# A change to a kernel

A Trainium2 kernel in raw Bass. Each change is traced through the code before it is run; then its result is given, and at the end why.

## The inputs

From the reference program:

~~~python
D_MODEL = 1024
BATCH = 1
SEQ = 512
DEPTH = 2
N_A_LAYERS = DEPTH // 2
N_B_LAYERS = DEPTH - N_A_LAYERS
HEAD_DIM = 64
SB_HEADS = D_MODEL // HEAD_DIM
NSA_HEADS = D_MODEL // HEAD_DIM
NSA_KV_GROUPS = 4
NSA_HPG = NSA_HEADS // NSA_KV_GROUPS
CMP_LEN = 32
CMP_STRIDE = 16
CMP_HIDDEN = 256
SEL_LEN = 64
SEL_TOPK = 16
WINDOW = 512
D_FF = 4 * D_MODEL
ROPE_THETA = 500000.0
ROT_DIM = HEAD_DIM // 4
Q_BLOCK = 128
NORM_EPS = 1e-5
NEG = -1e30
FORCED_SCORE = 1e6
DEPTH_2 = 1
MIX_WIDTH = D_MODEL
SWA_Q_HEADS = 8
SWA_KV_HEADS = 2
SWA_GROUP = SWA_Q_HEADS // SWA_KV_HEADS
WINDOW_2 = 128
BLOCK = 128
DIFF_HEADS = 4
DIFF_VDIM = 2 * HEAD_DIM
SWA_Q_COLS = SWA_Q_HEADS * HEAD_DIM
SWA_KV_COLS = SWA_KV_HEADS * HEAD_DIM
DIFF_QK_COLS = DIFF_HEADS * 2 * HEAD_DIM
DIFF_V_COLS = DIFF_HEADS * DIFF_VDIM
IN_COLS = SWA_Q_COLS + 2 * SWA_KV_COLS + 2 * DIFF_QK_COLS + DIFF_V_COLS
SWA_OUT = SWA_Q_HEADS * HEAD_DIM
DIFF_OUT = DIFF_HEADS * DIFF_VDIM
MEM_LEN = 256
CROSS_HEADS = 4
def setup_inputs(seed=0):
    out = dict(first_inputs(seed))
    for name, value in second_inputs(seed + 1).items():
        if name != "x":
            out[name + "_2"] = value
    return out
def setup_inputs(seed=0):
    import zlib
    import numpy as np
    out = dict(_drawn_inputs(seed))
    spreads = {}
    factors = {'kv_norm': 8.0,
     'nsa_gate_b': 4.53,
     'g_mix_2': 4.641,
     'sinks_2': 8.0,
     'lambda_q1_2': 6.379,
     'lambda_k1_2': 4.569,
     'lambda_k2_2': 4.039,
     'g_diff_2': 5.433,
     'g_cross_2': 8.0,
     'g_mem_2': 8.0,
     'g_mlp_2': 10.011,
     'g_final_2': 8.33}
    for name, (base, spread) in spreads.items():
        noise = np.random.default_rng([zlib.crc32(name.encode()), seed]).standard_normal(out[name].shape)
        drawn = base * np.exp(spread * noise) if base else spread * noise
        out[name] = __import__('jax').numpy.asarray(drawn.astype(out[name].dtype))
    for name, factor in factors.items():
        out[name] = (out[name] * factor).astype(out[name].dtype)
    return out
~~~

## The kernel

This version passes the check below. Parts that the changes do not touch are left out, as marked.

~~~python
import concourse.bass as bass
from concourse import mybir
from concourse.alu_op_type import AluOpType as ALU
from contextlib import ExitStack
import numpy as np
F32 = mybir.dt.float32
F32R = mybir.dt.float32r
I32 = mybir.dt.int32
ACT = mybir.ActivationFunctionType
AXL = mybir.AxisListType
P = 128
S = 512
D = 1024
KT = D // P
QT = S // P
MEM = 256
HD = 64
BLK = 256
# ... lines 19 to 46 left out
def build_program(nc, dram, out):
    b = FIRST
    with ExitStack() as ctx:
# ... lines 50 to 57 left out
        def sem(name):
            return ctx.enter_context(nc.semaphore(name))
        KB = 1024
        x = place("x_res", [P, KT, S])
        HOFF = base[0]
        h_hi = place("h_hi", [P, KT, S], F32R)
        h_lo = place("h_lo", [P, KT, S], F32R)
        w_raw = place("w_raw", [P, 2, KT, BLK])
        w_hi = place("w_hi", [P, 2, KT, BLK], F32R)
        w_lo = place("w_lo", [P, 2, KT, BLK], F32R)
# ... lines 68 to 70 left out
        AOFF = base[0]
# ... lines 72 to 76 left out
        v_kv = place("v_kv", [P, QT, S])
        k_cmp = place("k_cmp", [P, 4, 2, NCP])
        v_cmp = place("v_cmp", [P, 4, HD])
# ... lines 80 to 86 left out
        ident = place("ident", [P, P])
# ... lines 88 to 95 left out
        w2c = place("w2c", [P, 2, 2, HD])
# ... lines 97 to 106 left out
        lamw = place("lamw", [P, 4, HD], at=AOFF + 32 * KB)
        lams = place("lams", [P, 8], at=AOFF + 34 * KB)
        lamp = place("lamp", [P, HD], at=AOFF + 35 * KB)
        assert base[0] <= nc.sbuf_usable_end, (base[0], nc.sbuf_usable_end)
        sb_qk = place("sb_qk", [P, 16, S], at=AOFF)
        v_sb = place("v_sb", [P, QT, 2 * S], at=AOFF + 32 * KB)
        step_raw = place("step_raw", [P, KT, S], at=OOFF + 16 * KB)
        left = place("left", [P, 3, 2, 5 * P], at=HOFF)
        leftT = place("leftT", [P, 2, 2, 5 * P], at=HOFF + 15 * KB)
        scaled_rows = place("scaled_rows", [P, 2, S], at=NOFF)
        tok_raw = place("tok_raw", [P, 4, 4, BLK], at=AOFF)
        tok_lo = place("tok_lo", [P, 4, 4, BLK], F32R, at=AOFF)
        tok_hi = place("tok_hi", [P, 4, 4, BLK], F32R, at=AOFF + 16 * KB)
# ... lines 120 to 123 left out
        first_product = place("first_product", [P, BLK], at=XOFF)
# ... lines 125 to 134 left out
        n_probsT = place("n_probsT", [P, 2, 2, 5 * P], at=HOFF + 20 * KB)
        cmpT = place("cmpT", [P, 2, S], at=NOFF + KB)
        cstat = place("cstat", [P, 4, 16], at=NOFF)
        cpre, cwork, cexpb = (place("c" + n, [P, 2 * BLK], at=OOFF + 2 * i * KB) for i, n in enumerate(("pre", "work", "expb")))
        cact = place("cact", [P, 2, 4 * NCMP], at=OOFF + 6 * KB)
        cval = place("cval", [P, 2, 4, 4, NCP], at=OOFF + 16 * KB)
        gates_T = place("gates_T", [HD, S], at=OOFF + 20 * KB)
# ... lines 142 to 148 left out
        va = place("va", [P, QT, P], at=AOFF + 26 * KB)
# ... lines 150 to 155 left out
        f_probsT = place("f_probsT", [P, 2, 2, S], at=HOFF + 20 * KB)
        d_sq = place("d_sq", [P, S], at=XOFF)
        f_min, f_nm, f_sink, f_sum, f_rcp = (place("f_" + n, [P, 4, 2, 2], at=XOFF + (4 + i) * KB)
                                             for i, n in enumerate(("min", "nm", "sink", "sum", "rcp")))
# ... lines 160 to 177 left out
        ps = ctx.enter_context(nc.psum_tensor("ps", [P, 8, S], F32))
        flat = ps[:, :, :].rearrange("p a b -> p (a b)")
        raw_landed = [sem("raw_landed0"), sem("raw_landed1")]
        hi_ready, split_ready = sem("hi_ready"), sem("split_ready")
        tile_done, tile_free = sem("tile_done"), sem("tile_free")
        x_landed = [sem("x_landed%d" % i) for i in range(4)]
        w_landed = [sem("w_landed%d" % i) for i in range(3)]
        wf_hi, wf_lo, sums_landed = sem("wf_hi"), sem("wf_lo"), sem("sums_landed")
        first_landed, const_landed, mem_landed, pos_landed = sem("first_landed"), sem("const_landed"), sem("mem_landed"), sem("pos_landed")
        out_stored, shifted, dup_k, dup_a = sem("out_stored"), sem("shifted"), sem("dup_k"), sem("dup_a")
        sq_ready, acc_ready, sum_done = sem("sq_ready"), sem("acc_ready"), sem("sum_done")
        std_ready, rstd_ready = sem("std_ready"), sem("rstd_ready")
        mem_hi, mem_split, mem_squared, mem_added, final1_ready = (sem(n) for n in (
            "mem_hi", "mem_split", "mem_squared", "mem_added", "final1_ready"))
        rstd_copied, xg_ready, xp_ready = (sem(n) for n in ("rstd_copied", "xg_ready", "xp_ready"))
        hhi_ready, h_ready, xn_ready = sem("hhi_ready"), sem("h_ready"), sem("xn_ready")
        hid_y, hid_hi, hid_ready, hid_scaled = sem("hid_y"), sem("hid_hi"), sem("hid_ready"), sem("hid_scaled")
        tok_made, tok_gained, tok_high, tok_ready = sem("tok_made"), sem("tok_gained"), sem("tok_high"), sem("tok_ready")
        sums_made, sums_high, plain_high, plain_ready = sem("sums_made"), sem("sums_high"), sem("plain_high"), sem("plain_ready")
        product_done, product_copied, product_added = sem("product_done"), sem("product_copied"), sem("product_added")
        warm_ready = sem("warm_ready")
        late_done, late_free = sem("late_done"), sem("late_free")
        k_mask, k_s, k_left, k_scan, k_scaled, k_step, k_shi, k_slo, k_t, k_c, k_pv, k_hi, k_lo = (sem("k_" + n) for n in (
            "mask", "s", "left", "scan", "scaled", "step", "shi", "slo", "t", "c", "pv", "hi", "lo"))
        inputs_high, inputs_low = sem("inputs_high"), sem("inputs_low")
        c_s, c_mx, c_nm, c_p, c_rc, c_pn, c_t, c_c0, c_c1, c_pv, c_ohi, c_olo = (sem("x_" + n) for n in (
            "s", "mx", "nm", "p", "rc", "pn", "t", "c0", "c1", "pv", "ohi", "olo"))
        n_s, n_mx, n_nm, n_p, n_rc, n_pn, n_pv, n_ohi, n_olo = (sem("n_" + n) for n in (
            "s", "mx", "nm", "p", "rc", "pn", "pv", "ohi", "olo"))
        n_t, n_c0, n_c1 = sem("n_t"), sem("n_c0"), sem("n_c1")
        b_added, b_hi, b_split, half_ready, cgel, cexp, ccmp, ccmp_done = (sem("c_" + n) for n in (
            "add", "bhi", "bsplit", "half", "gel", "exp", "cmp", "done"))
        cturned = sem("c_turned")
        part_high, part_ready, gates_turned = sem("part_high"), sem("part_ready"), sem("gates_turned")
        t_swapped, t_sines, t_cosines, t_turned = sem("t_swapped"), sem("t_sines"), sem("t_cosines"), sem("t_turned")
        gsum, g_ready, lam_s, lam_e, consts_ready = sem("gsum"), sem("g_ready"), sem("lam_s"), sem("lam_e"), sem("consts_ready")
        trig_v, trig_a = sem("trig_v"), sem("trig_a")
        r_swapped, r_sines, r_cosines, r_turned = sem("r_swapped"), sem("r_sines"), sem("r_cosines"), sem("r_turned")
        f_s, f_mx, f_low, f_bias, f_snk, f_p, f_den, f_rc, f_scaled, f_a, f_t, f_c0, f_c1, f_pv, f_hi, f_lo = (sem("f_" + n) for n in (
            "s", "mx", "low", "bias", "snk", "p", "den", "rc", "scaled", "a", "t", "c0", "c1", "pv", "hi", "lo"))
        va_turned, va_ready = sem("va_turned"), sem("va_ready")
        d_od, d_squared, d_summed, d_log, d_rstd, d_scaled, d_turned, d_hi, d_lo = (sem("d_" + n) for n in (
            "od", "squared", "summed", "log", "rstd", "scaled", "turned", "hi", "lo"))
# ... lines 221 to 225 left out
        def span(start, n):
            return bass.ds(start, n) if not isinstance(start, int) else slice(start, start + n)
# ... lines 228 to 230 left out
        g_of = lambda name: gain[:, GAINS.index(name), :]
# ... lines 232 to 243 left out
        for i, k in enumerate(NORMS.values()):
# ... lines 245 to 257 left out
        def scalar_tile(act, name, t, squares=True, splits=True, final=None):
# ... lines 259 to 264 left out
                act.wait_ge(tile_free, 4 + 2 * k["first"] + t + 1)
# ... lines 266 to 268 left out
            for p, (src, n, g, into) in enumerate(k["squares"] if squares else []):
# ... lines 270 to 273 left out
        def vector_tile(dve, name, t, squares=True, splits=True):
            k = NORMS[name]
            m = len(k["splits"])
            for p, (src, n, g, hi, lo) in enumerate(k["splits"] if splits else []):
# ... lines 278 to 284 left out
            for p, (src, n, g, into) in enumerate(k["squares"] if squares else []):
# ... lines 286 to 370 left out
        def tensor_idle(pe, rows, n):
            for _ in range(n):
                pe.matmul(ps[:, IDLE_BANK, :], rows[:, 0:P], rows, start=True, stop=True)
# ... lines 374 to 392 left out
        def pool_final(pool):
            for n, t in enumerate(POOL_TILES):
# ... lines 395 to 400 left out
        def vector_place(dve, name, root, first=0, n=KT):
# ... lines 402 to 416 left out
        def gained_parts(blk):
            g = g_of("kv" if blk < GATE else "mix1")
            if blk in VALUES:
                k0 = 4 * VALUES.index(blk)
                return [(S * k, S, g[:, k0 + k:k0 + k + 1]) for k in range(4)]
            return [(BLK * k, HD if blk == GATE else BLK, g[:, k:k + 1]) for k in range(KT)]
# ... lines 423 to 426 left out
        def scalar_split(act, blk, par, half):
            act.wait_ge(raw_landed[par], 16 * half + 16)
            wait(act, tile_done, 2 * blk - 2)
            if is_gained(blk):
                parts = gained_parts(blk)
                for i, (at, n, g) in enumerate(parts):
# ... lines 433 to 438 left out
        def vector_split(dve, blk, par):
            if is_gained(blk):
                parts = gained_parts(blk)
                dve.wait_ge(part_high, GAINED.index(blk) + 1)
                for i, (at, n, g) in enumerate(parts):
# ... lines 444 to 498 left out
        def tensor_block_T(pe, blk, par, r_hi, r_lo, n, ready=None, tiles=(0, 1), root=None, order=tuple(range(KT)), last=None, inner=None,
                           midway=None, late=0):
            if is_gained(blk):
                pe.wait_ge(part_ready, GAINED.index(blk) + 1)
# ... lines 503 to 548 left out
        def tensor_wide(pe, blk, half, a_hi, a_lo, banks, inner=None, free_at=None):
# ... lines 550 to 552 left out
            if is_gained(blk):
                pe.wait_ge(part_ready, GAINED.index(blk) + 1)
# ... lines 555 to 579 left out
        def tensor_linear_T(pe, first, n, r_hi, r_lo, tokens=S, ready=None, root=None, between=None, order=tuple(range(KT)), last=None, late=0):
# ... lines 581 to 587 left out
        def tensor_linear_N(pe, first, n, plan, between=None):
# ... lines 589 to 598 left out
        def scalar_linear(act, first, n, root=None, between=None):
# ... lines 600 to 605 left out
        def vector_linear(dve, first, n, evacuate, root=None, between=None):
# ... lines 607 to 675 left out
        def tensor_mlp(pe, m, name):
# ... lines 677 to 720 left out
            def late_output(slot):
# ... lines 722 to 726 left out
                for i, (t, c) in enumerate(LATE[slot]):
# ... lines 728 to 747 left out
        def scalar_mlp(act, m, name, following):
# ... lines 749 to 773 left out
            def copy_product(slot):
                n = SEVENS * m + HIDDEN[slot] - PLAIN
                act.wait_ge(product_done, n + 1)
                act.activation(first_product[:, :], ps[:, extra_bank(slot) + 1, 0:BLK], ACT.Copy).then_inc(product_copied, 1)
# ... lines 778 to 810 left out
        def vector_mlp(dve, m, name, following):
# ... lines 812 to 834 left out
            def add_products(slot):
# ... lines 836 to 839 left out
                two = lambda bank: ps[:, bank, :].rearrange("p (a b) -> p a b", a=2)
                twice = lambda ap: ap.unsqueeze(1).broadcast_to([P, 2, BLK])
# ... lines 842 to 846 left out
                dve.tensor_tensor(q[:, 2, :], ps[:, c, BLK:2 * BLK], q[:, 1, :], ALU.add).then_inc(product_added, 1)
                dve.wait_ge(product_added, 3 * n + 2)
                dve.tensor_tensor(q[:, 1:4:2, :], twice(ps[:, c, 0:BLK]), q[:, 1:3, :], ALU.add).then_inc(product_added, 1)
# ... lines 850 to 867 left out
            def output(slot):
                blk, v = first + slot, OUTPUT[slot]
                for i in (0, 2):
                    t, bank = 4 * (v % 2) + i, output_bank(blk, slot, i)
                    dve.wait_ge(tile_done, 2 * blk + i // 2 + 1)
                    dve.tensor_tensor(x[:, t:t + 2, :], ps[:, bank:bank + 2, :], x[:, t:t + 2, :], ALU.add).then_inc(tile_free, 1)
# ... lines 874 to 878 left out
            x_part = lambda k, side: x[:, k, BLK * side:BLK * side + BLK]
            def token_difference():
                dve.wait_ge(acc_ready, NORMS[name]["a1"])
                dve.tensor_tensor(tok_raw[:, 0, :, :], x[:, 0:4, BLK:2 * BLK], x[:, 0:4, 0:BLK], ALU.subtract).then_inc(tok_made, 1)
# ... lines 883 to 891 left out
            def tokens_low():
                for n, i in enumerate((0, 2)):
# ... lines 894 to 896 left out
            for slot in range(SLOTS):
# ... lines 898 to 918 left out
                elif slot in HIDDEN:
                    plain_hidden(slot)
                elif slot in OUTPUT:
                    output(slot)
                if late >= 0:
                    vector_tile(dve, following, late, squares=False)
                    for t in range(late + 1, late + 4):
                        late_output(t)
                        vector_tile(dve, following, t - 1, splits=False)
# ... lines 928 to 933 stand in the diff
        BLOCKS = (((0, 0), (0, 3), (1, 3), (2, 3), (3, 3)), ((0, 1), (0, 2), (1, 1), (1, 2), (2, 2)))
        def segment(k, i):
            t = TILES[k % 2][i]
            at = P * (TILES[k % 2][0] + 1) if i else 0
            return t, at, P * (t + 1)
        EARLY = 3
        def left_of(k):
            return left[:, k % 3, :, :]
        def score_bank(k):
            return 4 if k < EARLY else 0
        def tensor_sb(pe):
            def scores(k):
                p = k // 2
                for i in (0, 1):
                    t, at, w = segment(k, i)
                    if k != EARLY:
                        wait(pe, k_left, 2 * (k - 1) + i + 1)
                    for e in (0, 1):
                        r = slice(HD * e, HD * e + HD)
                        mm = pe.matmul(ps[:, score_bank(k) + 2 * i + e, 0:w], sb_qk[r, p, P * t:P * t + P], sb_qk[r, PAIRS + p, 0:w],
                                       start=True, stop=True)
                    mm.then_inc(k_s, 1)
# ... lines 956 to 966 stand in the diff
                pe.wait_ge(k_c, k + 1)
                if k % 2 == 0:
# ... lines 969 to 976 stand in the diff
                pe.wait_ge(k_left, 2 * EARLY)
                pe.wait_ge(const_landed, 16 * len(CONSTS))
                turn(0)
                pe.wait_ge(tile_free, 4 + 2 * b["sb_o"])
                for m in range(EARLY, STEPS):
                    scores(m)
                    values(m - 3)
                    turn(m - 2)
# ... lines 985 to 991 left out
        def scalar_sb(act):
            def beta(k):
                wait(act, k_t, k - 2)
                for i in (0, 1):
                    t, at, w = segment(k, i)
                    act.wait_ge(k_s, 2 * k + i + 1)
                    bank = score_bank(k) + 2 * i
                    act.activation(left_of(k)[:, :, at:at + w], ps[:, bank:bank + 2, 0:w], ACT.Sigmoid,
                                   scale=-HD ** -0.5).then_inc(k_left, 1)
            def copy(k):
                act.wait_ge(k_t, k + 1)
                wait(act, k_pv, k - 1)
                act.activation(leftT[:, k % 2, :, :].rearrange("p a b -> p (a b)"), flat[:, 4 * S:4 * S + 10 * P],
# ... lines 1005 to 1027 left out
        def vector_sb(dve):
            backwards = lambda buf: buf.rearrange("p a b -> p (a b)")[:, ::-1]
            def scan(k):
                dve.wait_ge(k_left, 2 * k + 2)
                dve.tensor_tensor_scan(backwards(left_of(k)), backwards(left_of(k)), backwards(stick_mask[:, k % 2, :, :]), 1.0,
# ... lines 1033 to 1043 left out
        def pool_sb(pool):
# ... lines 1045 to 1047 left out
            for a in (0, 1):
                for e in (0, 1):
                    for i in (0, 1):
                        t, at, w = segment(a, i)
                        pool.tensor_copy(stick_mask[:, a, e, at + w - P:at + w], m_stick[:, :]).then_inc(k_mask, 1)
            pool.wait_ge(rstd_ready, NORMS["mix0"]["i"] + 1)
            for t in range(KT):
                rows, step = scaled_rows[:, t % 2, :], step_raw[:, t, :]
                pool.tensor_tensor(rows, x[:, t, :], rstd[:, :], ALU.mult).then_inc(k_scaled, 1)
                pool.wait_ge(k_scaled, t + 1)
                pool.tensor_scalar(step[:, 0:1], rows[:, 0:1], -1.0, None, ALU.mult)
                pool.tensor_tensor(step[:, 1:S], rows[:, 0:S - 1], rows[:, 1:S], ALU.subtract).then_inc(k_step, 1)
# ... lines 1060 to 1069 left out
        def tensor_cross(pe):
            def scores(h):
                wait(pe, c_p, h)
                pe.wait_ge(inputs_low, inputs_done(h, "q"))
                for t in range(QT):
                    for kc in range(2):
                        rows = slice(P * t, P * t + P)
                        mm = three(pe, ps[:, SCORE_BANK + t // 2, MEM * (t % 2):MEM * (t % 2) + MEM],
                                   q_hi[:, 2 * h + kc, rows], q_lo[:, 2 * h + kc, rows], mk_hi[:, 2 * h + kc, :], mk_lo[:, h, kc, :],
                                   kc == 0, kc == 1)
                mm.then_inc(c_s, 1)
            def turn(h):
# ... lines 1082 to 1084 left out
                for j in range(2):
                    for t in range(QT):
                        mm = pe.transpose(ps[:, TURN_BANK + j, P * t:P * t + P], x_probs[:, h % 2, t, P * j:P * j + P], ident[:, :])
                mm.then_inc(c_t, 1)
            def values(h):
# ... lines 1090 to 1097 left out
                for mt in range(2):
                    for j in range(2):
                        if h < SPLIT_VALUES:
                            cols = slice(P * mt, P * mt + P)
# ... lines 1102 to 1173 left out
        def vector_cross(dve):
            def largest(h):
                dve.wait_ge(c_s, h + 1)
                dve.tensor_reduce(x_max[:, h, :], flat[:, S * SCORE_BANK:S * SCORE_BANK + QT * MEM].rearrange("p (a b) -> p a b", a=QT),
# ... lines 1178 to 1237 left out
        ND, NF = 8, 16
        DIFF_Q = (0, 1, 4, 5)
        EARLY_F = 2
        def weights_of(n):
            return f_early[:, n, :, :] if n < EARLY_F else f_probs[:, n % 4, :, :]
        def bank(n, i, e):
            if n < EARLY_F:
                return 4 + 2 * i + e
            if n < ND:
                return 2 * i + e
            return 2 * (n % 2 if n < NF - 1 else 0) + e
        def bank_at(n, i):
            return 0 if n < ND else part(n, i)[1]
        SWA_SEGMENTS = (((0, 0, 0, P), (1, P, 0, 2 * P)), ((2, 0, P, 2 * P), (3, 2 * P, 2 * P, 2 * P)))
        SWA_BLOCKS = (((0, 0), (0, 1), (1, 1)), ((1, 2), (2, 2), (2, 3), (3, 3)))
        def part(n, i):
            if n < ND:
                t, at, w = segment(n, i)
                return t, at, 0, w
            return SWA_SEGMENTS[n % 2][i]
        def blocks(n):
            return BLOCKS[n % 2] if n < ND else SWA_BLOCKS[n % 2]
        def block_at(n, j, t):
            i = [part(n, i)[0] for i in (0, 1)].index(t)
            return part(n, i)[1] + P * j - part(n, i)[2]
        def diff_rows(c):
            return slice(HD * c, HD * c + HD)
        def tensor_mixed(pe):
            def scores(n):
                if n == 4:
                    pe.wait_ge(r_turned, 8)
                if n == ND:
                    pe.wait_ge(dup_a, 64)
                for i in (0, 1):
# ... lines 1272 to 1274 left out
                    elif n <= ND:
# ... lines 1276 to 1278 left out
                    for e in (0, 1):
                        r = diff_rows(e)
                        if n < ND:
# ... lines 1282 to 1286 left out
                        at = bank_at(n, i)
                        if n == 0 and i == 1 and e == 1:
                            pe.wait_ge(va_ready, 1)
                        mm = pe.matmul(ps[:, bank(n, i, e), at:at + w], q, k, start=True, stop=True)
                    mm.then_inc(f_s, 1)
            def turn(n):
                if n < ND:
                    pe.wait_ge(f_a, n + 1)
                else:
# ... lines 1296 to 1310 stand in the diff
                        wait(pe, d_od, h - 1)
                    for m, (j, t) in enumerate(blocks(n)):
                        mm = pe.matmul(ps[:, 6 + h % 2, P * t:P * t + P], turned[:, P * m:P * m + P], vd[:, j, P * h:P * h + P],
                                       start=(n % 2 == 0 and m == 0), stop=(n % 2 == 1 and m == 4))
                else:
                    p = n // 2 - 4
                    pe.wait_ge(f_c1, n - ND + 1)
                    if n % 2 == 0 and p < 2:
                        pe.wait_ge(d_od, 3 + p)
                    if n % 2 == 0 and p >= 2:
# ... lines 1321 to 1328 stand in the diff
                pe.wait_ge(f_mx, 2 * NF - 4)
                wait(pe, d_lo, 2 * i)
                for h in (2 * i, 2 * i + 1):
                    pe.wait_ge(d_scaled, h + 1)
                    for t in range(QT):
                        mm = pe.transpose(ps[:, 2 + h % 2, P * t:P * t + P], od[:, h, P * t:P * t + P], ident[:, :])
                mm.then_inc(d_turned, 1)
            def first_scores():
                pe.wait_ge(r_turned, 4)
# ... lines 1338 to 1364 left out
        def scalar_mixed(act):
            def expo(n):
                act.wait_ge(f_mx, 2 * n + 2)
                bias = f_min
                if n >= ND:
                    act.wait_ge(f_bias, n - ND + 1)
                    act.activation(f_sink[:, n % 4, :, :], f_sink[:, n % 4, :, :], ACT.Exp).then_inc(f_snk, 1)
                    bias = f_nm
                for i in (0, 1):
                    t, at, k0, w = part(n, i)
                    for e in (0, 1):
                        ins = act.activation(weights_of(n)[:, e, at:at + w], weights_of(n)[:, e, at:at + w], ACT.Exp, scale=-1.0,
                                             bias=bias[:, n % 4, e, i:i + 1], accum_out=f_sum[:, n % 4, e, i:i + 1])
                ins.then_inc(f_p, 1)
            def copy(n):
                act.wait_ge(f_t, n + 1)
                wait(act, f_pv, n - 1)
                w = P * len(blocks(n))
                act.activation(f_probsT[:, n % 2, :, :].rearrange("p a b -> p (a b)")[:, 0:w], flat[:, 4 * S:4 * S + w],
                               ACT.Copy).then_inc(f_c0, 1)
            def high(n):
                if n >= ND and n % 2:
# ... lines 1387 to 1398 left out
            def value_copy(act):
                act.wait_ge(va_turned, 1)
                act.activation(va[:, :, :].rearrange("p a b -> p (a b)"), ps[:, 7, :], ACT.Copy).then_inc(va_ready, 1)
# ... lines 1402 to 1420 left out
        def vector_mixed(dve):
            def largest(n):
                wait(dve, f_t, n - 3)
                for i in (0, 1):
                    t, at, k0, w = part(n, i)
                    dve.wait_ge(f_s, 2 * n + i + 1 if n < ND else 2 * n + 2)
                    off = bank_at(n, i)
                    mask = m_causal[:, S - w:S] if n < ND else m_swa[:, 2 * P - w:2 * P]
                    for e in (0, 1):
                        ins = dve.tensor_tensor_reduce(weights_of(n)[:, e, at:at + w], ps[:, bank(n, i, e), off:off + w], mask, -HD ** -0.5, BIG,
                                                       ALU.add, ALU.min, f_min[:, n % 4, e, i:i + 1])
                    ins.then_inc(f_mx, 1)
                if n >= ND:
# ... lines 1434 to 1437 left out
                    dve.wait_ge(f_low, n - ND + 1)
                    dve.tensor_tensor(f_sink[:, n % 4, :, :], f_nm[:, n % 4, :, :], both(sinks), ALU.add).then_inc(f_bias, 1)
            def inverse(n):
                dve.wait_ge(f_p, n + 1)
                if n >= ND:
                    dve.wait_ge(f_snk, n - ND + 1)
                    dve.tensor_tensor(f_sum[:, n % 4, :, :], f_sum[:, n % 4, :, :], f_sink[:, n % 4, :, :], ALU.add).then_inc(f_den, 1)
                    dve.wait_ge(f_den, n - ND + 1)
                dve.reciprocal(f_rcp[:, n % 4, :, :], f_sum[:, n % 4, :, :]).then_inc(f_rc, 1)
            def combine(n):
                if n >= ND:
                    return
                dve.wait_ge(f_scaled, n + 1)
                for i in (0, 1):
                    t, at, k0, w = part(n, i)
                    ins = dve.scalar_tensor_tensor(out=weights_of(n)[:, 0, at:at + w], in0=weights_of(n)[:, 0, at:at + w],
                                                   scalar=f_rcp[:, n % 4, 0, i:i + 1], in1=weights_of(n)[:, 1, at:at + w],
                                                   op0=ALU.mult, op1=ALU.add)
                ins.then_inc(f_a, 1)
            def copy(n):
                if n < ND:
# ... lines 1459 to 1461 left out
                w = P * len(blocks(n))
                dve.tensor_copy(f_probsT[:, n % 2, 1, 0:w], ps[:, 5, 0:w]).then_inc(f_c1, 1)
            def output(n):
                if n % 2 == 0:
                    return
                if n < ND:
# ... lines 1468 to 1514 left out
            def each(m):
# ... lines 1516 to 1521 left out
                if m in (8, 10, 11):
                    sums((8, 10, 11).index(m))
# ... lines 1524 to 1532 left out
        def pool_mixed(pool):
            for n in range(NF):
                pool.wait_ge(f_rc, n + 1)
                if n >= ND:
                    for i in (0, 1):
                        t, at, k0, w = part(n, i)
                        both = weights_of(n)[:, :, at:at + w]
                        ins = pool.tensor_tensor(both, both, f_rcp[:, n % 4, :, i].unsqueeze(2).broadcast_to([P, 2, w]), ALU.mult)
                    ins.then_inc(f_scaled, 1)
                else:
                    for i in (0, 1):
                        t, at, k0, w = part(n, i)
                        ins = pool.tensor_scalar(weights_of(n)[:, 1, at:at + w], weights_of(n)[:, 1, at:at + w],
# ... lines 1546 to 1552 left out
        cs_max, cs_sum, cs_gate = (sem("cs_" + n) for n in ("max", "sum", "gate"))
        GROUPS = 4
        NSA = []
        for g in range(GROUPS):
            units = [(g, 2 * g + i, half, br) for i in (0, 1) for half in (0, 1) for br in (0, 1)]
# ... lines 1558 to 1560 left out
        CMP_AT = [NSA.index((g, None, 0, 0)) for g in range(GROUPS)]
# ... lines 1562 to 1565 left out
        def probs_of(n):
            return n_early[:, n, :, :] if n < EARLY_N else n_probs[:, n % 4, :, :]
        def score_at(n, i, e):
            return (4 if n < EARLY_N else 0) + 2 * i + e
        def n_heads(n):
            return sum(NSA[m][1] is not None for m in range(n))
        def tensor_nsa(pe):
            def scores(n):
                g, p, half, br = NSA[n]
# ... lines 1575 to 1585 left out
                if half + br == 0:
                    pe.wait_ge(t_turned, 5 + p)
                for i in (0, 1):
                    t, at, w = segment(half, i)
                    wait(pe, n_mx, 2 * (n - 1) + i + 1)
                    for e in (0, 1):
                        r = slice(HD * e, HD * e + HD)
                        mm = pe.matmul(ps[:, score_at(n, i, e), 0:w], q_rot[r, p, P * t:P * t + P], n_keys[br][r, g, 0:w],
                                       start=True, stop=True)
                    mm.then_inc(n_s, 1)
            def turn(n):
                g, p, half, br = NSA[n]
                pe.wait_ge(n_pn, n + 1)
                if n == 0:
                    pe.wait_ge(n_mx, 2 * EARLY_N)
                wait(pe, n_c0, n)
                wait(pe, n_c1, n_heads(n))
                if p is None:
# ... lines 1604 to 1614 stand in the diff
                if p is None:
                    return
                rows = lambda e: slice(HD * e, HD * e + HD)
                if half + br == 0:
                    wait(pe, n_olo, p)
                pe.wait_ge(n_c0, n + 1)
                pe.wait_ge(n_c1, n_heads(n) + 1)
                if half + br == 2:
                    pe.wait_ge(n_c0, CMP_AT[g] + 1)
                    for e in (0, 1):
                        hh = 2 * (p % 2) + e
                        r = slice(NCP * hh, NCP * hh + NCP)
# ... lines 1627 to 1634 stand in the diff
                pe.wait_ge(dup_k, 256)
                pe.wait_ge(g_ready, 1)
                pe.wait_ge(cgel, 5)
                scores(0)
            def rest():
                turn(0)
                scores(2)
                values(0)
                scores(3)
# ... lines 1644 to 1658 left out
        def scalar_nsa(act):
            def expo(n):
                g, p, half, br = NSA[n]
                if p is None:
                    act.wait_ge(n_nm, g + 1)
                    act.activation(pcmp[:, :], pcmp[:, :], ACT.Exp, scale=HD ** -0.5).then_inc(n_p, 1)
                    return
                act.wait_ge(n_mx, 2 * n + 2)
                for i in (0, 1):
                    t, at, w = segment(half, i)
                    for e in (0, 1):
                        ins = act.activation(probs_of(n)[:, e, at:at + w], probs_of(n)[:, e, at:at + w], ACT.Exp, scale=-1.0,
                                             bias=n_min[:, n % 4, e, i:i + 1], accum_out=n_sum[:, n % 4, e, i:i + 1])
                ins.then_inc(n_p, 1)
            def copy(n):
                g, p, half, br = NSA[n]
                act.wait_ge(n_t, n + 1)
                if p is None:
                    wait(act, n_pv, n_heads(CMP_AT[g - 1]) if g > 1 else 0)
# ... lines 1678 to 1680 left out
                wait(act, n_pv, n_heads(n) - 1)
                act.activation(n_probsT[:, n % 2, :, :].rearrange("p a b -> p (a b)")[:, 0:S], ps[:, 4, :], ACT.Copy).then_inc(n_c0, 1)
            def high(n):
                p = NSA[n][1]
                if p is not None and LAST_OF[p] == n:
                    act.wait_ge(n_pv, n_heads(n) + 1)
# ... lines 1687 to 1701 left out
        def vector_nsa(dve):
            def largest(n):
                g, p, half, br = NSA[n]
# ... lines 1705 to 1716 left out
                for i in (0, 1):
                    t, at, w = segment(half, i)
                    dve.wait_ge(n_s, 2 * n + i + 1)
                    for e in (0, 1):
                        ins = dve.tensor_tensor_reduce(probs_of(n)[:, e, at:at + w], ps[:, score_at(n, i, e), 0:w], m_causal[:, S - w:S],
                                                       -HD ** -0.5, BIG, ALU.add, ALU.min, n_min[:, n % 4, e, i:i + 1])
                    ins.then_inc(n_mx, 1)
            def inverse(n):
                g, p, t, br = NSA[n]
# ... lines 1726 to 1737 left out
            def copy(n):
                g, p, t, br = NSA[n]
# ... lines 1740 to 1742 left out
                wait(dve, n_pv, n_heads(n) - 1)
                dve.tensor_copy(n_probsT[:, n % 2, :, :].rearrange("p a b -> p (a b)")[:, S:10 * P],
                                flat[:, 5 * S:4 * S + 10 * P]).then_inc(n_c1, 1)
# ... lines 1746 to 1754 left out
            def rest():
                copy(0)
                for m in range(2, NU + 5):
# ... lines 1758 to 1765 left out
                    for at, part in enumerate((vector_cosine, vector_sine, vector_turned_sum)):
# ... lines 1767 to 1769 left out
        def pool_nsa(pool):
            def scale(n):
                g, p, half, br = NSA[n]
                for i in (0, 1):
                    t, at, w = segment(half, i)
                    for e in (0, 1):
                        c = 16 * (br + 1) + 2 * p + e
                        ins = pool.tensor_scalar(probs_of(n)[:, e, at:at + w], probs_of(n)[:, e, at:at + w],
# ... lines 1778 to 1780 left out
            for n in range(NU):
                g, p, half, br = NSA[n]
# ... lines 1783 to 1801 left out
        def scalar_turn(act, r):
# ... lines 1803 to 1806 left out
            for to, at, sign in HALVES:
                ins = act.activation(swap_of(r)[to:to + 32, :], src[at:at + 32, :], ACT.Copy, scale=sign)
# ... lines 1809 to 1824 left out
        def scalar_swap(act, first, n):
            for k in range(first, first + n):
                act.wait_ge(tile_free, 4 + 2 * b["in"] + k + 1)
                wait(act, r_turned, k - 7)
                for to, at, sign in HALVES:
                    ins = act.activation(swapped[to:to + 32, k % 8, :], inp[at:at + 32, k, :], ACT.Copy, scale=sign)
# ... lines 1831 to 1847 left out
        def tensor_compress(pe, c, half):
# ... lines 1849 to 1852 left out
            for k in range(KT):
                r = slice((16 * c + 8 * half + k) * TC, (16 * c + 8 * half + k + 1) * TC)
                mm = three(pe, ps[0:TC, SQUEEZE_BANK[c], 0:BLK], bh[:, r], bl[:, r], w_hi[:, blk % 2, k, :],
                           w_lo[:, blk % 2, k, :], half == 0 and k == 0, half == 1 and k == KT - 1)
            mm.then_inc(tile_done, 2)
        def tensor_turn_hidden(pe):
            pe.wait_ge(cgel, 4)
            for m in range(4):
                mm = pe.transpose(ps[:, 6, TC * m:TC * m + TC], cwork[0:TC, P * m:P * m + P], ident[0:TC, 0:TC])
            mm.then_inc(cturned, 1)
        def tensor_compressed(pe):
            pe.wait_ge(cgel, 5)
            pe.wait_ge(tile_free, 4 + 2 * QUERIES[2] + 2)
            for rows in (slice(0, HD), slice(HD, P)):
                for m in range(2):
                    pe.matmul(ps[rows, 2, 0:TC], w2c[:, 0, m, :], cact[:, m, :], start=(m == 0), stop=(m == 1))
            for g in range(4):
                for m in range(2):
                    mm = pe.matmul(ps[:, 3, HD * g:HD * g + HD], cval[:, m, g, :, :].rearrange("p a b -> p (a b)"),
# ... lines 1872 to 1875 left out
        def pool_compress(pool):
# ... lines 1877 to 1880 left out
            for c in range(2):
                for g in range(4):
                    src = kv_nat[HD * (g % 2):HD * (g % 2) + HD, 2 * c + g // 2, :]
                    pool.dma_start(e_cmp[0:HD, c, g, :], src).then_inc(shifted, 16)
                    pool.dma_start(e_cmp[HD:P, c, g, 0:S - 1], src[:, 1:S]).then_inc(shifted, 16)
# ... lines 1886 to 1897 left out
            for dst, t0 in ((k_slc, 4), (k_win, 6)):
                for g in range(4):
                    for half in range(2):
                        pool.dma_start(dst[HD * half:HD * half + HD, g, :],
                                       kv_nat[HD * (g % 2):HD * (g % 2) + HD, t0 + g // 2, :]).then_inc(dup_k, 16)
# ... lines 1903 to 1915 left out
        def vector_squeezed(dve, c):
            dve.wait_ge(tile_done, 2 * SQUEEZE[c][1] + 2)
            dve.tensor_copy(cpre[0:TC, BLK * c:BLK * c + BLK], ps[0:TC, SQUEEZE_BANK[c], 0:BLK]).then_inc(tile_free, 2)
# ... lines 1919 to 1941 left out
        def vector_compressed(dve):
# ... lines 1943 to 1946 left out
            dve.tensor_copy(v_cmp[:, :, :], ps[:, 3, 0:4 * HD].rearrange("p (g n) -> p g n", g=4)).then_inc(ccmp_done, 1)
# ... lines 1948 to 1996 left out
        GATE_BANK = 4
        def tensor_gate_block(pe):
            par = GATE % 2
            pe.wait_ge(part_ready, GAINED.index(GATE) + 1)
# ... lines 2001 to 2012 left out
        def vector_gates(dve):
            gb = gate_b[:, :].unsqueeze(1).broadcast_to([P, QT, 48])
            turned = ps[:, GATE_BANK, :].rearrange("p (a b) -> p a b", a=QT)[:, :, 0:48]
            dve.wait_ge(gates_turned, 1)
            dve.tensor_tensor(gates[:, :, :], turned, gb, ALU.add).then_inc(gsum, 1)
# ... lines 2018 to 2048 left out
        def _(pool):
# ... lines 2050 to 2058 left out
            for k in range(2):
                for half in range(2):
                    pool.dma_start(ka_dup[HD * half:HD * half + HD, k, :], inp[HD * k:HD * k + HD, 12, :]).then_inc(dup_a, 16)
# ... lines 2062 to 2131 left out
        def _(act):
# ... lines 2133 to 2195 left out
            for t in ACT_STORES:
                if t in POOL_TILES:
                    act.wait_ge(xp_ready, POOL_TILES.index(t) + 1)
# ... lines 2199 to 2202 left out
        def _(dve):
# ... lines 2204 to 2255 left out
            dve.tensor_tensor(gates_T[:, :], ps[0:HD, 2 * (GATE % 2), :], rstd[0:HD, :], ALU.mult).then_inc(tile_free, 2)
# ... lines 2257 to 2377 left out
def layout(i):
    qkv = i["sb_w_qkv"][0]
    blocks = weight_blocks(qkv[:, :2 * D]) + wide_blocks(qkv[:, 2 * D:]) + weight_blocks(i["sb_w_o"][0]) + mlp_blocks(i["mlp_w1"][0], i["mlp_w2"][0])
# ... lines 2381 to 2397 left out
    rows = lambda a: np.ascontiguousarray(np.broadcast_to(a, (P,) + a.shape))
# ... lines 2399 to 2421 left out
~~~

## The check

Each version is built for the chip and then run in the instruction-level simulator with its race detector on. The run must end, and the outputs must be finite and agree with the reference within bounds. A version can fail by a data race, a semaphore race, a deadlock, NaN or inf, wrong values, a read of memory that it has not written, or a refusal by the build. The simulator fills memory that was never written with NaN and refuses most reads of bytes that still belong to an earlier tile.

## Change 1, to the kernel above

~~~diff
--- before.py
+++ after.py
@@ -928,6 +928,18 @@
                         vector_tile(dve, following, t, squares=False)
                 if late == 4:
                     vector_tile(dve, following, KT - 1, splits=False)
+        TURN_ORDER = tuple((h, (n + 8 * (1 - h)) % 10) for n in range(10) for h in (0, 1))
+        def half_at(h, n):
+            return S * h + HD * n if n < 8 else 2 * S + P * h + HD * (n - 8)
+        def turn_half(pe, h, at, tile):
+            rows, to = slice(HD * h, HD * h + HD), flat[:, 4 * S + at:4 * S + at + HD]
+            mm = pe.transpose(to, tile[rows, :], ident[rows, rows])
+            return mm
+        def both_halves(turned, n):
+            first, halves = (turned[:, 0:2 * S], 0) if n < 8 else (turned[:, 2 * S:10 * P], 8)
+            return first.rearrange("p (a b) -> p a b", a=2)[:, :, HD * (n - halves):HD * (n - halves) + HD]
+        def by_halves(bank):
+            return bank.rearrange("p (a b) -> p a b", a=2)
         PAIRS = 8
         STEPS = 2 * PAIRS
         TILES = ((3, 0), (2, 1))
@@ -956,11 +968,10 @@
             def turn(k):
                 pe.wait_ge(k_scan, k + 1)
                 wait(pe, k_c, k)
-                for e in (0, 1):
-                    for n, (j, t) in enumerate(BLOCKS[k % 2]):
-                        at = segment(k, TILES[k % 2].index(t))[1] + P * j
-                        mm = pe.transpose(flat[:, 4 * S + P * (5 * e + n):4 * S + P * (5 * e + n) + P],
-                                          left_of(k)[:, e, at:at + P], ident[:, :])
+                for h, n in TURN_ORDER:
+                    j, t = BLOCKS[k % 2][n % 5]
+                    at = segment(k, TILES[k % 2].index(t))[1] + P * j
+                    mm = turn_half(pe, h, half_at(h, n), left_of(k)[:, n // 5, at:at + P])
                 mm.then_inc(k_t, 1)
             def values(k):
                 p = k // 2
@@ -969,8 +980,8 @@
                     wait(pe, k_lo, p)
                 for n, (j, t) in enumerate(BLOCKS[k % 2]):
                     for e in (0, 1):
-                        mm = pe.matmul(ps[HD * e:HD * e + HD, 7, P * t:P * t + P], v_sb[:, j, P * p + HD * e:P * p + HD * e + HD],
-                                       leftT[:, k % 2, e, P * n:P * n + P], start=(k % 2 == 0 and n == 0),
+                        mm = pe.matmul(by_halves(ps[HD * e:HD * e + HD, 7, P * t:P * t + P]), v_sb[:, j, P * p + HD * e:P * p + HD * e + HD],
+                                       both_halves(leftT[:, k % 2, :, :].rearrange("p a b -> p (a b)"), 5 * e + n), start=(k % 2 == 0 and n == 0),
                                        stop=(k % 2 == 1 and n == 4))
                 mm.then_inc(k_pv, 1)
             def rest():
@@ -1296,15 +1307,20 @@
                     pe.wait_ge(f_scaled, n + 1)
                 wait(pe, f_c0, n)
                 wait(pe, f_c1, n - ND)
-                for e in (0,) if n < ND else (0, 1):
+                if n < ND:
                     for m, (j, t) in enumerate(blocks(n)):
                         at = block_at(n, j, t)
-                        to = flat[:, (4 + e) * S + P * m:(4 + e) * S + P * m + P]
-                        mm = pe.transpose(to, weights_of(n)[:, e, at:at + P], ident[:, :])
+                        mm = pe.transpose(flat[:, 4 * S + P * m:4 * S + P * m + P], weights_of(n)[:, 0, at:at + P], ident[:, :])
+                else:
+                    for e in (0, 1):
+                        for m, (j, t) in enumerate(blocks(n)):
+                            at = block_at(n, j, t)
+                            for h in (0, 1):
+                                mm = turn_half(pe, h, S * h + HD * (e * len(blocks(n)) + m), weights_of(n)[:, e, at:at + P])
                 mm.then_inc(f_t, 1)
             def values(n):
                 pe.wait_ge(f_c0, n + 1)
-                turned = f_probsT[:, n % 2, :, :].rearrange("p a b -> p (a b)")
+                turned = f_probsT[:, n % 2, :, :].rearrange("p a b -> p (a b)")[:, 0:2 * S]
                 if n < ND:
                     h = n // 2
                     if n % 2 == 0:
@@ -1321,8 +1337,8 @@
                         pe.wait_ge(f_lo, p - 1)
                     for m, (j, t) in enumerate(blocks(n)):
                         for e in (0, 1):
-                            mm = pe.matmul(ps[HD * e:HD * e + HD, 6 + p % 2, P * t:P * t + P],
-                                           va[:, j, HD * (p // 2):HD * (p // 2) + HD], turned[:, S * e + P * m:S * e + P * m + P],
+                            mm = pe.matmul(by_halves(ps[HD * e:HD * e + HD, 6 + p % 2, P * t:P * t + P]),
+                                           va[:, j, HD * (p // 2):HD * (p // 2) + HD], both_halves(turned, e * len(blocks(n)) + m),
                                            start=(n % 2 == 0 and m == 0), stop=(n % 2 == 1 and m == 3))
                 mm.then_inc(f_pv, 1)
             def turn_diff(i):
@@ -1604,11 +1620,10 @@
                     for t in range(QT):
                         mm = pe.transpose(ps[:, 4, P * t:P * t + P], pcmp[:, P * t:P * t + P], ident[:, :])
                 else:
-                    for e in (0, 1):
-                        for m, (j, t) in enumerate(BLOCKS[half]):
-                            at = segment(half, TILES[half].index(t))[1] + P * j
-                            c = 4 * S + P * (5 * e + m)
-                            mm = pe.transpose(flat[:, c:c + P], probs_of(n)[:, e, at:at + P], ident[:, :])
+                    for h, m in TURN_ORDER:
+                        j, t = BLOCKS[half][m % 5]
+                        at = segment(half, TILES[half].index(t))[1] + P * j
+                        mm = turn_half(pe, h, half_at(h, m), probs_of(n)[:, m // 5, at:at + P])
                 mm.then_inc(n_t, 1)
             def values(n):
                 g, p, half, br = NSA[n]
@@ -1627,8 +1642,8 @@
                         pe.matmul(ps[rows(e), 7, :], v_cmp[r, g, :], cmpT[r, g % 2, :], start=False, stop=False)
                 for m, (j, t) in enumerate(BLOCKS[half]):
                     for e in (0, 1):
-                        mm = pe.matmul(ps[rows(e), 7, P * t:P * t + P], v_kv[:, j, BLK * br + HD * g:BLK * br + HD * g + HD],
-                                       n_probsT[:, n % 2, e, P * m:P * m + P], start=(half + br == 0 and m == 0),
+                        mm = pe.matmul(by_halves(ps[rows(e), 7, P * t:P * t + P]), v_kv[:, j, BLK * br + HD * g:BLK * br + HD * g + HD],
+                                       both_halves(n_probsT[:, n % 2, :, :].rearrange("p a b -> p (a b)"), 5 * e + m), start=(half + br == 0 and m == 0),
                                        stop=(half == 1 and br == 1 and m == 4))
                 mm.then_inc(n_pv, 1)
             def first_scores(pe):
~~~

### Trace

**Step 1. The hunks.**
- Helpers: `TURN_ORDER`, `half_at`, `turn_half`, `both_halves`, `by_halves`. They touch PSUM columns from `4 * S` (banks 4 to 6) and `ident`.
- `tensor_sb.turn`: 10 transposes of [128,128] become 20 of [64,128]. `k_t` is still incremented by the last one.
- `tensor_sb.values`: bank 7 output viewed as [64,2,64], moving operand from `leftT` as [128,2,64].
- `tensor_mixed.turn`: the `n < ND` branch is rewritten with the same addresses, and `n >= ND` uses halves in banks 4 and 5.
- `tensor_mixed.values`: `turned` is cut to `2 * S`, and the SWA branch reads by halves from `f_probsT`.
- `tensor_nsa.turn` and `values`: as in sb, with `n_probsT`.

**Step 2. What does one half transpose compute, and is it legal?** `pe.transpose(to, tile[rows, :], ident[rows, rows])` has input [64,128] at partition 0 or 64, identity [64,64] on the same partitions, and output [128,64]. Rows and columns of `ident` are cut equally, so h=1 takes the diagonal block 64..127, which is again an identity. The output shape is the reverse of the input shape. The kernel already transposes with a smaller identity (`ident[0:TC, 0:TC]`), and `scores` already contracts rows 64..127. Start partitions 0 and 64 are allowed row-tile positions. Output column j is query `64*h + j` of the block. Legal and correct.

**Step 3. Do the addresses cover the copied region exactly once?** In `half_at`, h=0 with n=0..7 gives columns 0..511 (bank 4). h=1 with n=0..7 gives 512..1023 (bank 5). For n=8,9, h=0 gives 1024..1151 and h=1 gives 1152..1279 (bank 6). The total is 1280 = `10 * P`, without overlap, and no 64-column piece crosses a bank boundary. `TURN_ORDER` runs h=0 over 8,9,0..7 and h=1 over 0..9, so each of the 20 pairs occurs once. The sb copy reads `flat[:, 4 * S:4 * S + 10 * P]`, so all its bytes are written.

**Step 4. Does the reader use the same layout?** `both_halves` for n=0 takes columns 0..63 and 512..575; for n=7, 448..511 and 960..1023. For n=8 the slice is 1024..1279 with b=128, giving 1024..1087 and 1152..1215; n=9 gives 1088..1151 and 1216..1279. These equal `half_at(0, n)` and `half_at(1, n)`. The conditional tuple selects the pair as a whole, so `halves` is 8 only with the second slice. The turn names a block by `n // 5` (head) and `n % 5` (block); `values` asks for `5 * e + n`. For e=1, block 3, both give 8. The result is [head 1, block 3] with queries 0..63 then 64..127, which `by_halves` puts into the contiguous 128 columns at `P * t`. The count of 128 matches on both sides, and dim 0 remains the partition dim. No mismatch.

**Step 5. Can two row tiles collide in one bank?** The Trainium skill's PSUM page says that different row tiles must not write one bank × quadrant at the same time, and every half transpose writes all four quadrants. The order by hand: (0,8) bank 6, (1,0) bank 5, (0,9) bank 6, (1,1) bank 5, (0,0) bank 4, (1,2) bank 5. In the middle, (0,3) bank 4 and (1,5) bank 5. At the end, (0,6) bank 4, (1,8) bank 6, (0,7) bank 4, (1,9) bank 6. Neighbours with different h never share a bank. Only bank 6 is used by both row tiles: h=0 at positions 0 and 2, h=1 at positions 17 and 19. Fourteen transposes stand between position 2 and position 17. The TensorE page states that MATMULs start and end in program order, so position 17 starts after many others have begun and drained. Overlap would need a span of fourteen issue gaps, while the tiles' issue is strictly ordered. What remains is whether the race detector demands a semaphore here; the Trainium skill does not say, and the printed lines do not show it.

**Step 6. The following turn.** Turn k+1 begins with (0,8) in bank 6, after turn k ended with (1,9) there. `wait(pe, k_c, k)` puts the previous copy between them, and that copy waited for `k_t`. In nsa, `wait(pe, n_c0, n)` and `wait(pe, n_c1, n_heads(n))` cover bank 4 by ACT and banks 5 and 6 by DVE: `flat[:, 5 * S:4 * S + 10 * P]`. The early score banks 4 to 7 are released by `k_left` at `2 * EARLY` and `n_mx` at `2 * EARLY_N`. Ordered.

**Step 7. Is `k_t` on the last transpose enough?** It sits on (1,9), while (0,7) was issued on another row tile just before. Ends are also in program order by the TensorE page, which calls a single increment on the last tile sound; `scores` relies on this with e=0,1 and one `k_s`. The counts are unchanged: one increment per turn.

**Step 8. Mixed, `n >= ND`.** For n=8, `SWA_BLOCKS[0]` has 3 blocks: indices 0..5, columns 0..383 in bank 4 for h=0 and in bank 5 for h=1. ACT copies w=384 from `4 * S` into `f_probsT[...]` at 0; DVE copies `ps[:, 5, 0:w]` into its second half. For n=9 there are 4 blocks: indices 0..7, 512 columns in each bank. Consecutive h always alternate banks 4 and 5, and no bank receives both row tiles. `values` asks `e * len(blocks(n)) + m`, the same index, always below 8, so the cut to `2 * S` suffices. At n=8, e=1, m=2, index 5 reads 320..383 of each half, inside w. Both copies are awaited: `f_c0` at n+1 and `f_c1` at `n - ND + 1`. In the earlier code bank meant head; now it means query half, and both sides follow.

**Step 9. Mixed, `n < ND`.** `flat[:, 4 * S + P * m:...]` is the former address with e=0. `turned` ends at 1024 and the reader needs 5 × 128 = 640. At the change from n=7 to n=8, `wait(pe, f_c0, n)` asks for 8, so ACT has left both banks 4 and 5. Unchanged.

**Step 10. Written bits and accumulation.** A transpose that clears bits does so in banks 4, 5 and 6, where sb and nsa hold no open group: their sums are in bank 7. Mixed sums lie in banks 6 and 7, while the transposes of its `turn` use 4 and 5. The `start` and `stop` conditions of `values` are identical, and each output covers the same 128 columns and 64 partitions, so later blocks see the same bits.

**Step 11. NSA remainder.** The `p is None` branch keeps full transposes into bank 4. In the other, `for h, m in TURN_ORDER` shadows neither n, `half` nor `p`; `probs_of(n)[:, m // 5, at:at + P]` is head then block. `n_probsT` columns 0..511 come from ACT, 512..1279 from DVE, and both are awaited before `values`.

**Step 12. Weighing.** No printed line yields a wrong address, an unwritten read or a count change. The riskiest access is bank 6 written from both row tiles; `TURN_ORDER` closes it with fourteen in-order transposes between. A smaller doubt is whether the builder takes the three-dimensional matmul views; their counts match. The forecast is that the version passes.

Verdict before the run: it passes the check (chance of passing: 83 in 100).

### Result

The version failed with a data race.

~~~text
PsumBankConflict: PSUM bank conflict (core 0): PE WRITE(ps) and the earlier PE WRITE(ps) both use PSUM bank 6, partitions 0-31, and nothing orders them: the earlier instruction is PE instruction #612 and engine PE is only synchronized with PE instructions through #537. PSUM collision: two Tensor Engine matmuls from different row tiles (stationary operands at SBUF partitions 0 and 64, tiling mode 64x128) write the same PSUM bank quadrant (partitions 0-127 and 0-127) without ordering. The PE array runs different row tiles of one tiling mode concurrently; on trn2 this is NRT error 1004 (PSUM_COLLISION) at 4 or more fp32 columns per matmul and silently wrong sums at 1-2 columns.
Prior Instruction I-1266 :  PE Matmult out=[dt.float32@ps_set+3136:[[4096, 128], [1, 64]]] in=[dt.float32@ident_69_set:[[128, 64], [1, 64]], dt.float32@left_100_set+1024:[[3840, 64], [1, 128]]] start_tensor_calc=True stop_tensor_calc=True is_transpose=True tile_size=(64, 128) tile_position=(0, 0) 
Current Instruction I-1281 :  PE Matmult out=[dt.float32@ps_set+3200:[[4096, 128], [1, 64]]] in=[dt.float32@ident_69_set+8256:[[128, 64], [1, 64]], dt.float32@left_100_set+246656:[[3840, 64], [1, 128]]] start_tensor_calc=True stop_tensor_calc=True is_transpose=True tile_size=(64, 128) tile_position=(64, 0) 
~~~

## Trying a fix

The message names two transposes in bank 6. The prior one writes from column 3136 = `4 * S` + 1088, which is `half_at(0, 9)`, on row tile (0, 0). The current one writes from 3200 = `4 * S` + 1152, `half_at(1, 8)`, on row tile (64, 0). `TURN_ORDER` puts them at positions 2 and 17 with no wait between, and PE is synchronized only through #537, before #612. Step 5 took issue order and distance for the missing ordering. `turn_half` set this off: each row tile has 640 columns, so both spill into bank 6, while bank 7 holds the sums. A repair can make PE wait for the completion of (0,9), the last h=0 write there, before (1,8). `tensor_nsa.turn` has the same order and needs the same repair; mixed keeps one bank per row tile.

~~~diff
--- before.py
+++ after.py
@@ -206,4 +206,5 @@
             "s", "mx", "nm", "p", "rc", "pn", "pv", "ohi", "olo"))
         n_t, n_c0, n_c1 = sem("n_t"), sem("n_c0"), sem("n_c1")
+        k_six, n_six = sem("k_six"), sem("n_six")
         b_added, b_hi, b_split, half_ready, cgel, cexp, ccmp, ccmp_done = (sem("c_" + n) for n in (
             "add", "bhi", "bsplit", "half", "gel", "exp", "cmp", "done"))
@@ -972,5 +973,9 @@
                     j, t = BLOCKS[k % 2][n % 5]
                     at = segment(k, TILES[k % 2].index(t))[1] + P * j
+                    if (h, n) == (1, 8):
+                        pe.wait_ge(k_six, k + 1)
                     mm = turn_half(pe, h, half_at(h, n), left_of(k)[:, n // 5, at:at + P])
+                    if (h, n) == (0, 9):
+                        mm.then_inc(k_six, 1)
                 mm.then_inc(k_t, 1)
             def values(k):
@@ -1624,5 +1629,9 @@
                         j, t = BLOCKS[half][m % 5]
                         at = segment(half, TILES[half].index(t))[1] + P * j
+                        if (h, m) == (1, 8):
+                            pe.wait_ge(n_six, n_heads(n) + 1)
                         mm = turn_half(pe, h, half_at(h, m), probs_of(n)[:, m // 5, at:at + P])
+                        if (h, m) == (0, 9):
+                            mm.then_inc(n_six, 1)
                 mm.then_inc(n_t, 1)
             def values(n):
~~~

The increment sits on (0,9), fires at its completion, and precedes the wait before (1,8), so bank 6 passes from one row tile to the other in order and no deadlock arises. Counts are one per turn: k + 1 in sb, `n_heads(n)` + 1 in nsa, where the `p is None` turns add none. Two semaphores are new; the printed ones leave room for them. A later conflict hidden behind this one is the main risk, since the run stopped in an early turn. Chance of passing: 85 in 100.

The patched version passed the check.

The run confirms that a completion wait before (1,8) orders the two row tiles in bank 6; the patched version was not run on a chip. The patch cures the fault and adds one wait to each sb turn and to each nsa turn that transposes by halves, so (1,8) can no longer start before (0,9) has completed; the mixed turns get none. The two counts take it that the turns are issued in rising order, and part of the code that issues them is left out. All halves stay. The waits on `k_six` and `n_six` were run together, so no run shows that the nsa one is needed; its printed order is the same.

## Why change 1 failed

The rule that decides the case is in the message and on the Trainium skill's PSUM page: row tiles of one tiling mode run concurrently, so software must order their writes to one bank quadrant. Before the change, each turn transposed all 128 rows in a single row tile, for which queue order is enough. A true overlap on a chip gives error 1004 at 4 or more fp32 columns per matmul, as here; whether these two transposes would overlap there was not run.

The trace in hindsight. Step 5 went wrong. It found bank 6 written by both row tiles, counted positions 2 and 17 correctly, and cited the PSUM rule. It then let "Fourteen transposes stand between" close the question, treating in-order start and end as proof that the first had drained. Distance in the queue is not a wait.

The step also left open whether the race detector demands a semaphore. The PSUM page settles who must order the writes: the ISA cannot restrict row tiles from using one bank at the same time, so "it's up to software to ensure synchronization between them". The printed loop `for h, n in TURN_ORDER` holds no `wait_ge` between (0, 9) and (1, 8), which shows the missing order before any run.

Step 12 named the right access and repeated the false closing. Step 11 passed over the same crossing in the nsa turn. Step 8 stands: there h=0 keeps bank 4 and h=1 bank 5. The patched version leaves those lines alone and passes.

To carry over. When a change splits TensorE work into row tiles, list the bank quadrants that each tile writes. For every bank quadrant that two row tiles of one tiling mode write, look at each change from one tile to the other for an explicit drain or a wait, direct or through another engine, on the completion of the earlier writes; spacing in the queue does not replace it.
